# A change to a kernel

A Trainium2 kernel in Tile. Each change is traced through the code before it is run; then its result is given, and at the end why.

## The inputs

From the reference program:

~~~python
D_MODEL = 2048
BATCH = 1
SEQ = 256
DEPTH = 1
DEC_BATCH = 8
DEC_SEQ = 8
PAST_LEN = 1024
PAGE_SIZE = 128
D_MIX = D_MODEL
D_HEAD_ATT = 64
D_ATT = D_MIX // 4
H_ATT = D_ATT // D_HEAD_ATT
Q_BLOCK = 128
D_SSD = D_MIX // 2
P_SSD = 64
H_SSD = D_SSD // P_SSD
G_SSD = 2
E_SSD = H_SSD // G_SSD
N_SSD = 128
SSD_CONV_W = 4
SSD_CONV_DIM = D_SSD + 2 * G_SSD * N_SSD
SSD_CHUNK = 128
C_CONF = D_MIX - D_ATT - D_SSD
CONF_W = 31
D_FF = 128 * ((8 * D_MODEL // 3 + 127) // 128)
FFN_CONV_W = 3
D_IN = 3 * D_ATT + D_SSD + SSD_CONV_DIM + H_SSD + 2 * C_CONF
EPS = 1e-6
kernel_name = "hybrid_stickbreak_ssd_conformer_step"
_first_inputs = setup_inputs
_narrow_inputs = setup_inputs
~~~

The reference program's inputs, by name, type and shape:

~~~text
x_prompt: float32 [1, 256, 2048]
x_sample: float32 [8, 8, 2048]
cache_k: float32 [1, 80, 128, 8, 64]
cache_v: float32 [1, 80, 128, 8, 64]
state_ssm: float32 [1, 8, 16, 64, 128]
state_ssd_conv: float32 [1, 8, 3, 1536]
state_conf_conv: float32 [1, 8, 30, 512]
state_ffn_conv: float32 [1, 8, 2, 5504]
page_table: int32 [8, 8]
norm_mix_g: float32 [1, 2048]
w_in: float32 [1, 2048, 5136]
att_logit_bias: float32 [1, 8]
att_norm_g: float32 [1, 512]
ssd_conv_w: float32 [1, 4, 1536]
ssd_conv_b: float32 [1, 1536]
ssd_dt_bias: float32 [1, 16]
ssd_a_log: float32 [1, 16]
ssd_d: float32 [1, 16]
ssd_norm_g: float32 [1, 1024]
conf_conv_w: float32 [1, 31, 512]
conf_conv_b: float32 [1, 512]
conf_ln_g: float32 [1, 512]
conf_ln_b: float32 [1, 512]
w_out: float32 [1, 2048, 2048]
norm_ffn_g: float32 [1, 2048]
w_up: float32 [1, 2048, 11008]
ffn_conv_w: float32 [1, 3, 5504]
ffn_conv_b: float32 [1, 5504]
w_down: float32 [1, 5504, 2048]
norm_final_g: float32 [2048]
~~~

## The kernel

This version passes the check below. Parts that the changes do not touch are left out, as marked.

~~~python
from contextlib import ExitStack
import numpy as np
import concourse.bass as bass
import concourse.bacc as bacc
import concourse.tile as tile
from concourse import mybir
from concourse.bass_utils import run_bass_kernel_spmd
F32 = mybir.dt.float32
F32R = mybir.dt.float32r
I32 = mybir.dt.int32
U32 = mybir.dt.uint32
AF = mybir.ActivationFunctionType
ALU = mybir.AluOpType
PSUM = bass.MemoryType.PSUM
P = 128
NT = 320
NS = 64
DM = 2048
KC = 16
FC = 43
EPS = 1e-6
NEG = -32768.0
RSQ0 = float(0x5F3759DF)
PAGES = 8
POOL = 80
RAWB, HIB, KVB = 4, 3, 2
GRP = [3, 8, 8, 8, 8, 8]
TT = [(0, 64), (64, 128), (192, 128)]
COLS = [("gffn", 16), ("gfin", 16), ("gatt", 4), ("sw", 48), ("sb", 12), ("sd", 8),
        ("gssd", 8), ("cw", 124), ("cb", 4), ("clg", 4), ("clb", 4), ("fw", 129), ("fb", 43),
        ("abias", 8), ("arow", 1), ("dtb", 16), ("alog", 16)]
COFF = {}
_o = 0
# ... lines 34 to 36 left out
NCOL = _o
def body(ctx, tc, a):
    nc = tc.nc
    V, S, T, G, D = nc.vector, nc.scalar, nc.tensor, nc.gpsimd, nc.sync
    def pool(name, bufs=1, space=None):
        if space is None:
            return ctx.enter_context(tc.tile_pool(name=name, bufs=bufs))
        return ctx.enter_context(tc.tile_pool(name=name, bufs=bufs, space=space))
    cp = pool("cp")
    wp = pool("wp")
    big = pool("big")
    rot = pool("rot")
    psm = pool("psm", 2, PSUM)
    psx = pool("psx", 4, PSUM)
    ones = cp.tile([P, P], F32, name="ones")
    nc.vector.memset(ones, 1.0)
    uid = [0]
    def nm(s):
        uid[0] += 1
        return f"{s}{uid[0]}"
    def mm(out, lhsT, rhs, start=False, stop=False):
        T.matmul(out, lhsT, rhs, start=start, stop=stop, skip_group_check=True)
    def tt(e, out, x, y, op):
        e.tensor_tensor(out=out, in0=x, in1=y, op=op)
    def stt(e, out, x, s, y, op0, op1):
        if e is G:
            assert op0 == ALU.mult and s == 1.0
            return tt(e, out, x, y, op1)
        e.scalar_tensor_tensor(out=out, in0=x, scalar=s, in1=y, op0=op0, op1=op1)
    def ts(e, out, x, s1, op0, s2=None, op1=None):
        if op1 is None:
            e.tensor_scalar(out, x, s1, None, op0=op0)
        else:
            e.tensor_scalar(out, x, s1, s2, op0=op0, op1=op1)
    def act(out, x, f, bias=0.0, scale=1.0):
        S.activation(out, x, f, bias=bias, scale=scale)
    def f32(x):
        return x.bitcast(F32)
    with tc.high_priority():
        warm = psx.tile([P, 512], F32, tag="mx", name="warm")
        for i in range(9):
            mm(warm[:, 0:P], ones, ones, start=True, stop=True)
    def t10(name, dt=F32):
        return big.tile([P, 8, NT], dt, tag="T10", name=name, bufs=8)
    x0 = [t10("x0a"), t10("x0b")]
    gm = cp.tile([P, KC], F32, name="gm")
    with tc.high_priority():
        D.dma_start(out=gm, in_=a["gm"])
    def xload(c, n):
        with tc.high_priority():
            D.dma_start(out=x0[c // 8][:, c % 8:c % 8 + n, :], in_=a["x"][:, c:c + n, :])
    with tc.high_priority():
        act(cp.tile([P, 1], F32, name="t0"), ones[:, 0:1], AF.Copy)
        raw0, lo0, hi0 = (wp.tile([P, 1024], F32 if n == "raw" else F32R, tag=n, name=nm(n), bufs=RAWB if n == "raw" else HIB)
                          for n in ("raw", "lo", "hi"))
        cut0 = [slice(0, 256), slice(256, 1024)]
        D.dma_start(out=raw0[:, cut0[0]], in_=a["w_in"][0, 0][:, cut0[0]])
        tc.keep_in_program_order(D.dma_start(out=x0[0][:, 0:1, :], in_=a["x"][:, 0:1, :]))
        tc.keep_in_program_order(D.dma_start(out=raw0[:, cut0[1]], in_=a["w_in"][0, 0][:, cut0[1]]))
        tc.keep_in_program_order(D.dma_start(out=x0[0][:, 1:2, :], in_=a["x"][:, 1:2, :]))
    cols = cp.tile([P, NCOL], F32, name="cols")
    def col(n, i=0, w=1):
        o = COFF[n][0]
        return cols[:, o + i:o + i + w]
    def wgran(src, nk, e=V):
        with tc.high_priority():
            raw = wp.tile([P, 1024], F32, tag="raw", name=nm("raw"), bufs=RAWB)
            lo = wp.tile([P, 1024], F32R, tag="lo", name=nm("lo"), bufs=HIB)
            hi = wp.tile([P, 1024], F32R, tag="hi", name=nm("hi"), bufs=HIB)
            n = nk * P
            D.dma_start(out=raw[:, :n], in_=src)
            act(hi[:, :n], raw[:, :n], AF.Copy)
            tt(e, lo[:, :n], raw[:, :n], f32(hi[:, :n]), ALU.subtract)
        return hi, lo, nk
    gens, done = [], []
    def spawn(g):
        gens.append(g)
        return g
    now = [0]
    def tick():
        now[0] += 1
        for g in list(gens):
            try:
                next(g)
            except StopIteration:
                gens.remove(g)
    def drain(*gs):
        while any(g in gens for g in gs):
            tick()
    def part(ps, gran, xh, xl, first, last):
        hi, lo, nk = gran
        for k in range(nk):
            h = hi[:, k * P:(k + 1) * P]
            l = lo[:, k * P:(k + 1) * P]
            mm(ps, h, xh[:, k, :], start=(first and k == 0))
            mm(ps, h, xl[:, k, :])
            mm(ps, l, xh[:, k, :], stop=(last and k == nk - 1))
            if k in (3, 7):
                tick()
    def mains(ps, parts):
        for i, (g, xh, xl) in enumerate(parts):
            part(ps, g, xh, xl, i == 0, i == len(parts) - 1)
    def pmain():
        return psm.tile([P, NT], F32, tag="mm", name=nm("mm"))
    def pmix(n=512):
        return psx.tile([P, n], F32, tag="mx", name=nm("mx"))
    def pav():
        return psx.tile([P, 512], F32, tag="av", name=nm("av"), bufs=2)
    def t320(n="t"):
        return rot.tile([P, NT], F32, tag="t320", name=nm(n), bufs=4)
    def rsq(ps, n, d, tag, wide=None):
# ... lines 148 to 150 left out
        else:
            v = rot.tile([P, n], F32, tag="rs_v" + tag, name=nm("v"))
            ri = rot.tile([P, n], I32, tag="rs_r" + tag, name=nm("r"))
            q = rot.tile([P, n], F32, tag="rs_q" + tag, name=nm("q"))
            r = ri.bitcast(F32)
        ts(V, v, ps, 1.0 / d, ALU.mult, EPS, ALU.add)
        V.tensor_scalar(ri, v.bitcast(I32), 1, None, op0=ALU.arith_shift_right)
        ts(V, ri, ri, -1.0, ALU.mult, RSQ0, ALU.add)
        for _ in range(3):
            tt(V, q, r, r, ALU.mult)
            stt(V, q, q, -0.5, v, ALU.mult, ALU.mult)
            stt(V, r, q, 1.5, r, ALU.add, ALU.mult)
        return r
    TS3 = [0, 64, 192]
    def tok_sum(ps, sq, start, stop):
        for i, t0 in enumerate(TS3):
            mm(ps[:, i:i + 1], sq[:, t0:t0 + P], one1, start=(start and i == 0), stop=stop)
    def tok_bcast(ps, r):
        for i, (t0, n) in enumerate(TT):
            mm(ps[:, t0:t0 + n], r[:, i:i + 1].to_broadcast([P, P]), ident[:, :n], start=(i == 0), stop=(i == 2))
    def c2(t, c):
        return t[c // 8][:, c % 8]
    def rms_sum(acc, n=1):
        ps = pmix()
        tok_sum(ps, acc, True, True)
        return rsq(ps[:, 0:3], 3, DM * n, "1")
    def rms_rows(r):
        pb = pmix()
        tok_bcast(pb, r)
        rb = rot.tile([P, NT], F32, tag="rb1", name=nm("rb"))
        V.tensor_copy(rb, pb[:, :NT])
        return rb
    xh = [t10("xha", F32R), t10("xhb", F32R)]
    xl = [t10("xla", F32R), t10("xlb", F32R)]
    def xsplit(c, n):
        with tc.high_priority():
            for c in range(c, c + n):
                act(c2(xh, c), c2(x0, c), AF.Copy, scale=gm[:, c:c + 1])
                stt(V, c2(xl, c), c2(x0, c), gm[:, c:c + 1], f32(c2(xh, c)), ALU.mult, ALU.subtract)
    first = []
    with tc.high_priority():
        act(hi0[:, cut0[0]], raw0[:, cut0[0]], AF.Copy)
        act(c2(xh, 0), c2(x0, 0), AF.Copy, scale=gm[:, 0:1])
        tt(V, lo0[:, cut0[0]], raw0[:, cut0[0]], f32(hi0[:, cut0[0]]), ALU.subtract)
        stt(V, c2(xl, 0), c2(x0, 0), gm[:, 0:1], f32(c2(xh, 0)), ALU.mult, ALU.subtract)
        act(c2(xh, 1), c2(x0, 1), AF.Copy, scale=gm[:, 1:2])
        act(hi0[:, cut0[1]], raw0[:, cut0[1]], AF.Copy)
        stt(V, c2(xl, 1), c2(x0, 1), gm[:, 1:2], f32(c2(xh, 1)), ALU.mult, ALU.subtract)
        tt(V, lo0[:, cut0[1]], raw0[:, cut0[1]], f32(hi0[:, cut0[1]]), ALU.subtract)
    first.append((hi0, lo0, 8))
    def wfirst(g):
        first.append(wgran(a["w_in"][g // 2, g % 2], 8))
    xload(2, 2)
    wfirst(1)
    xsplit(2, 2)
    wfirst(2)
    xload(4, 2)
    xsplit(4, 2)
    xload(6, 2)
    xsplit(6, 2)
    wfirst(3)
    xload(8, 4)
    xload(12, 4)
    sqt = [t10("sqa"), t10("sqb")]
    for c in range(8):
        act(c2(sqt, c), c2(x0, c), AF.Square)
    it_i = cp.tile([P, P], I32, tag="scr", name="it_i", bufs=1)
    G.iota(it_i, [[1, P]], base=0, channel_multiplier=0)
    itf = cp.tile([P, P], F32, name="itf")
    G.tensor_copy(itf, it_i)
    ip_i = cp.tile([P, 1], I32, name="ip_i")
    G.iota(ip_i, [[0, 1]], base=0, channel_multiplier=1)
    ipf = cp.tile([P, 1], F32, name="ipf")
    G.tensor_copy(ipf, ip_i)
    ident = cp.tile([P, P], F32, name="ident")
    ts(G, ident, itf, ipf, ALU.is_equal)
    identr = cp.tile([P, P], F32R, name="identr")
    ts(G, identr, itf, ipf, ALU.is_equal)
    triU = cp.tile([P, P], F32, name="triU")
    ts(G, triU, itf, ipf, ALU.is_ge)
    triS = cp.tile([P, P], F32, name="triS")
    ts(G, triS, itf, ipf, ALU.is_lt)
    mkP = cp.tile([P, P], F32R, name="mkP")
    ts(G, mkP, itf, ipf, ALU.is_ge, NEG, ALU.mult)
    mkD = cp.tile([P, P], F32R, name="mkD")
    ts(G, mkD, itf, ipf, ALU.is_lt, NEG, ALU.mult)
    one1 = ones[:, 0:1]
    zero1 = cp.tile([P, 1], F32, name="zero1")
    V.memset(zero1, 0.0)
    blk2 = cp.tile([P, 32], F32, name="blk2")
# ... lines 241 to 243 left out
    seqi = cp.tile([P, 1], I32, name="seqi")
    V.tensor_scalar(seqi, ip_i, 63, 3, op0=ALU.bitwise_and, op1=ALU.arith_shift_right)
    seqf = cp.tile([P, 1], F32, name="seqf")
    G.tensor_copy(seqf, seqi)
    smask2 = cp.tile([P, 8], F32, name="smask2")
    ts(G, smask2, itf[:, :8], seqf, ALU.is_equal)
    smask = smask2[:NS]
    same = cp.tile([NS, 8, 8], F32, name="same")
    G.tensor_copy(same, smask.unsqueeze(2).to_broadcast([NS, 8, 8]))
    samef = same.rearrange("p a b -> p (a b)")
    triU8 = cp.tile([NS, NS], F32, name="triU8")
    tt(G, triU8, triU[:NS, :NS], samef, ALU.mult)
    triS8 = cp.tile([NS, NS], F32, name="triS8")
    tt(G, triS8, triS[:NS, :NS], samef, ALU.mult)
    mk8 = cp.tile([P, NS], F32R, name="mk8")
    ts(G, mk8, itf[:, :NS], 0.0, ALU.mult)
    ts(G, mk8[:NS], triU8, 1.0, ALU.subtract, -NEG, ALU.mult)
    qi = cp.tile([P, 1], I32, name="qi")
    V.tensor_scalar(qi, ip_i, 7, None, op0=ALU.bitwise_and)
    qf = cp.tile([P, 1], F32, name="qf")
    G.tensor_copy(qf, qi)
    mkS = cp.tile([P, 8], F32, name="mkS")
    ts(G, mkS, itf[:, 0:8], qf, ALU.is_ge, NEG, ALU.mult)
    mod32 = cp.tile([P, 1], I32, name="mod32")
    V.tensor_scalar(mod32, ip_i, 31, None, op0=ALU.bitwise_and)
    modf = cp.tile([P, 1], F32, name="modf")
    G.tensor_copy(modf, mod32)
    sel16 = cp.tile([P, 16], F32, name="sel16")
    ts(G, sel16, itf[:, 0:16], modf, ALU.is_equal)
    onesr = cp.tile([P, P], F32R, name="onesr")
    half = cp.tile([P, P], F32R, name="half")
    hm2 = cp.tile([P, 8], F32, name="hm2")
    par_i = cp.tile([P, 2], I32, name="par_i")
    parf = cp.tile([P, 2], F32, name="parf")
    def g_ssdconst():
        ts(G, onesr, itf, 0.0, ALU.mult, 1.0, ALU.add)
        V.tensor_scalar(par_i[:, 0:1], ip_i, 1, None, op0=ALU.bitwise_and)
        V.tensor_scalar(par_i[:, 1:2], ip_i, 31, 1, op0=ALU.bitwise_and, op1=ALU.arith_shift_right)
        G.tensor_copy(parf, par_i)
        yield
        ts(G, half, itf, 64.0, ALU.is_ge, parf[:, 0:1], ALU.is_equal)
        ts(G, hm2, itf[:, :8], parf[:, 1:2], ALU.is_equal)
    blkT = cp.tile([P, 512], F32, name="blkT")
    def g_blkT():
        hd_i = blkT.bitcast(I32)
        G.iota(hd_i.rearrange("p (a b d) -> p a b d", a=4, b=2), [[32, 4], [1, 2], [0, 64]], base=0, channel_multiplier=0)
        yield
        V.tensor_copy(blkT, hd_i)
        ts(V, blkT, blkT, ipf, ALU.is_equal)
    wdt = cp.tile([P, KC, 32], F32, tag="scr", name="wdt", bufs=1)
    D.dma_start(out=wdt, in_=a["w_dt"])
    D.dma_start(out=cols, in_=a["cols"])
    tt(G, wdt, wdt, gm.unsqueeze(2).to_broadcast([P, KC, 32]), ALU.mult)
    pt = cp.tile([1, 64], I32, name="pt")
    D.dma_start(out=pt, in_=a["pt"])
    sst = cp.tile([P, 12, 8, 3], F32, name="sst")
    D.dma_start(out=sst, in_=a["sst"])
    sso = cp.tile([P, 12, 27], F32, name="sso")
    pq = pmix()
    def g_dtmm():
        yield
        for k in range(KC):
            q, j = k // 4, k % 4
            mm(pq[32 * j:32 * j + 32, :NT], wdt[:, k], c2(x0, k), start=(q == 0), stop=(q == 3))
    def s8(v):
        return v.rearrange("p (s t) -> p s t", s=8)
    def win(b):
        g0, g1 = [wgran(a["w_in"][b, kh], 8) for kh in range(2)]
        ps = pmain()
        mains(ps, [(g0, xh[0], xl[0]), (g1, xh[1], xl[1])])
        return ps
    def split(hi, lo, ch, src):
        act(hi[:, ch], src, AF.Copy)
        tt(V, lo[:, ch], src, f32(hi[:, ch]), ALU.subtract)
    def small(n, w=48):
        return rot.tile([P, w], F32, name=n)
# ... lines 320 to 322 left out
    acsr = rot.tile([P, NT], F32R, name="acsr")
    def g_dt():
# ... lines 325 to 332 left out
        for i in range(3):
            stt(V, dx[:, 16 * i:16 * i + 16], pdt[:, 16 * i:16 * i + 16], rt[:, i:i + 1], col("dtb", 0, 16), ALU.mult, ALU.add)
        act(de, dx, AF.Abs)
        act(de, de, AF.Exp, scale=-1.0)
        ts(V, dp, de, 2.0, ALU.add)
        V.reciprocal(dp, dp)
# ... lines 339 to 341 left out
        for k in (15, 13, 11, 9, 7, 5, 3):
            stt(V, dp, dp, 1.0 / k, ds2, ALU.add, ALU.mult)
        stt(V, dp, dp, 1.0, de, ALU.add, ALU.mult)
        ts(V, dx, dx, 0.0, ALU.max)
        stt(V, dt_, dp, 2.0, dx, ALU.mult, ALU.add)
        act(ea[:, 0:16], col("alog", 0, 16), AF.Exp)
        for i in range(3):
            o = slice(16 * i, 16 * i + 16)
            stt(V, da[:, o], dt_[:, o], -1.0, ea[:, 0:16], ALU.mult, ALU.mult)
        dax = t320("dax")[:, 0:144]
        V.memset(dax, 0.0)
# ... lines 353 to 355 left out
        am = cp.tile([NS, 8, 16], F32, tag="scr", name="am", bufs=1)
        V.tensor_copy(am, smask.unsqueeze(2).to_broadcast([NS, 8, 16]))
        tt(V, am, am, da[:NS, 0:16].unsqueeze(1).to_broadcast([NS, 8, 16]), ALU.mult)
        for _ in range(3):
            yield
# ... lines 361 to 377 left out
        for i, (t0, n) in enumerate(TT):
            mm(ps[:48, t0:t0 + n], d3[:n, i], triU8 if i == 0 else triU, start=(i == 0), stop=(i == 2))
        yield
        ah = rot.tile([P, NT], F32R, tag="t320", name="ah", bufs=4)[:48]
        act(ah, ps[:48, :NT], AF.Copy)
        ts(G, acsr, itf[:, 0:1].to_broadcast([P, NT]), 0.0, ALU.mult)
        act(acsr[:32], ps[:32, :NT], AF.Copy)
        tt(V, acsr[32:48], ps[32:48, :NT], f32(ah[32:]), ALU.subtract)
    actx = ExitStack()
    ap = actx.enter_context(tc.tile_pool(name="ap", bufs=1))
    mixF = t10("mixF")
    qT, kT = mixF[:, 0:4], mixF[:, 4:8]
    att = qT
    qpad = ap.tile([P, 4, 8, 32], F32, name="qpad")
    vtok = ap.tile([P, 3, 512], F32, name="vtok")
    wTm = ap.tile([P, 8, P], F32, name="wTm")
    G.memset(wTm[NS:], 0.0)
    ws = [ap.tile([P, NS], F32, name=f"ws{i}") for i in range(2)]
    arow = col("arow")
    nrow = ap.tile([P, 1], F32, name="nrow")
    ts(V, nrow, arow, -1.0, ALU.mult)
    nab = ap.tile([P, 8], F32, name="nab")
    ts(V, nab, col("abias", 0, 8), -1.0, ALU.mult)
    selfp = ap.tile([P, 8, 9], F32, name="selfp")
    V.memset(selfp, 1.0)
    car = ap.tile([P, 4], F32, name="car")
    cpair = ap.tile([P, 4], F32, name="cpair")
    rsel = ap.tile([P, 2], F32, name="rsel")
    ts(G, rsel[:, 1:2], modf, 16.0, ALU.is_ge)
    ts(G, rsel[:, 0:1], modf, 16.0, ALU.is_lt)
    def t384(tag):
        return ap.tile([P, 384], F32, tag=tag, name=nm(tag), bufs={"m": 5, "w": 3}[tag])
    def g_v(c, vch):
        yield
        D.dma_start(out=a["o_v"][:, c], in_=vch)
        pt3 = pmix()
        for i, t0 in enumerate(TS3):
            T.transpose(pt3[:, i * P:(i + 1) * P], vch[:, t0:t0 + P], ident)
        yield
        S.copy(vtok[:, :, c * P:(c + 1) * P], pt3[:, 0:3 * P].rearrange("p (i d) -> p i d", i=3))
    def keep(z, n, nb):
        m = t384("m")[:, 0:n]
        act(m, z, AF.Sigmoid, bias=nb, scale=-1.0)
        return m
    def take(z, n, b):
        w = t384("w")[:, 0:n]
        act(w, z, AF.Sigmoid, bias=b)
        return w
    def later(cum, m, n, init):
        V.tensor_tensor_scan(out=cum[:, ::-1], data0=m[:, ::-1], data1=zero1.to_broadcast([P, n]), initial=init,
                             op0=ALU.mult, op1=ALU.add)
    gv, g_s = [], []
    def g_self():
# ... lines 431 to 436 left out
        zm, mm_ = ws
        tt(V, s8(zm), s8(zs), mkS.unsqueeze(1).to_broadcast([P, 8, 8]), ALU.add)
        act(mm_, zm, AF.Sigmoid, bias=nrow, scale=-1.0)
        act(zm, zm, AF.Sigmoid, bias=arow)
        yield
        for s in range(8):
            later(selfp[:, s, 0:8], mm_[:, 8 * s:8 * s + 8], 8, 1.0)
        sv = selfp.rearrange("p (r e) k -> p r e k", e=2)
        tt(V, cpair, sv[:, :, 0, 0], rsel[:, 0:1].to_broadcast([P, 4]), ALU.mult)
        stt(V, cpair, sv[:, :, 1, 0], rsel[:, 1:2], cpair, ALU.mult, ALU.add)
        done.append("self")
        tt(V, s8(zm), s8(zm), selfp[:, :, 1:9], ALU.mult)
# ... lines 449 to 452 left out
        yield
        tt(V, wTm[:NS], tp[:NS, 0:P].unsqueeze(1).to_broadcast([NS, 8, P]), smask.unsqueeze(2).to_broadcast([NS, 8, P]), ALU.mult)
    pos = {}
    def pages(pr, hf, after=None):
        pu = pt[0:1].rearrange("p (s g) -> p s g", s=8)[:, 2 * pr:2 * pr + 2, 2 * hf:2 * hf + 2]
        if after is not None:
            q = ap.tile([1, 2, 2], I32, tag="pu", name=nm("pu"), bufs=2)
            V.scalar_tensor_tensor(out=q, in0=after[0:1, 0:4].bitcast(I32).rearrange("p (s g) -> p s g", s=2), scalar=0, in1=pu,
                                   op0=ALU.bitwise_and, op1=ALU.bitwise_or)
            pu = q
        with tc.high_priority(offset=10 ** 7):
            return [D.value_load(pu[0:1, e, j:j + 1], min_val=0, max_val=POOL - 1) for e in range(2) for j in range(2)]
    def load(regs):
        t = ap.tile([P, 4, 1024], F32, tag="kv", name=nm("kv"), bufs=KVB)
        with tc.high_priority(offset=10 ** 7):
            for j, r in enumerate(regs):
                D.dma_start(out=t[:, j], in_=a["ckv"][bass.ds(r, 1)].rearrange("a p n -> (a p) n"))
        return t
    def worker(prs, t0, lag, cyc):
        units = [(pr, hf) for pr in prs for hf in (3, 2, 1, 0)]
        kv = load(pages(*units[0]))
        def until(t):
            while now[0] < t:
                yield
        for n, (pr, hf) in enumerate(units):
# ... lines 478 to 480 left out
            po = [pos[gr][:, (2 * (pr % 2) + e) * P:(2 * (pr % 2) + e + 1) * P] for e in range(2)]
            yield from until(t0 + cyc * n if n else t0 - 5)
            z = pmix()[:, 0:256]
            for e in range(2):
                for c in range(4):
                    mm(z[32 * c:32 * c + 32, :], qpad[:, c, 2 * pr + e], kv[:, 2 * e:2 * e + 2, c * P:(c + 1) * P], start=(e == 0), stop=(e == 1))
            yield
            m = keep(z, 256, nrow)
            w = take(z, 256, arow)
            if n + 1 < len(units):
                regs = pages(*units[n + 1], m)
# ... lines 492 to 495 left out
            cum = ap.tile([P, 386], F32, tag="cum", name=nm("cum"), bufs=2)
# ... lines 497 to 509 left out
            for e in range(2):
                for j in range(2):
                    for c in range(4):
                        mm(po[e][32 * c:32 * c + 32, :], wT[:, j * P + 32 * c:j * P + 32 * c + 32], kv[:, 2 * e + j, 512 + c * P:512 + (c + 1) * P],
                           start=(hf == 3 and e == 0 and j == 0 and pr % 2 == 0), stop=(hf == 0 and j == 1))
            if n + 1 < len(units):
                kv = load(regs)
            if hf == 1:
                assert len(gv) == 4 and not any(g in gens for g in gv + g_s)
                for e in range(2):
                    for c in range(4):
# ... lines 521 to 541 left out
    def g_prompt(c):
# ... lines 543 to 549 left out
        for z in zz:
            mm(z[:, P:n], identr, mkP.unsqueeze(1).to_broadcast([P, 2, P]), stop=True)
        yield
        mw = []
        for i, z in enumerate(zz):
            h = 2 * c + i
            mw.append((keep(z[:, 0:n], n, nab[:, h:h + 1]), take(z[:, 0:n], n, col("abias", h))))
        yield
        for m, w in mw:
            cum = ap.tile([P, 386], F32, tag="cum", name=nm("cum"), bufs=2)
# ... lines 560 to 589 left out
    def g_prompts():
        for c in range(4):
            yield from g_prompt(c)
        done.append("prompts")
    def g_attnorm():
        b = slice(0, NS)
        asq = t320("asq")[:, 0:256].rearrange("p (c t) -> p c t", c=4)
        act(asq, att[:, :, b], AF.Square)
        for _ in range(2):
            yield
# ... lines 600 to 609 left out
        for c in range(4):
            stt(V, att[:, c, b], att[:, c, b], col("gatt", c), pb[:, NS * c:NS * c + NS], ALU.mult, ALU.mult)
    def g_attnorm_p():
        while "prompts" not in done:
# ... lines 614 to 618 left out
        for c in range(4):
            act(sq[c], att[:, c, b], AF.Square)
        for _ in range(4):
            yield
# ... lines 623 to 629 left out
        V.tensor_scalar(ri, v.bitcast(I32), 1, None, op0=ALU.arith_shift_right)
        ts(V, ri, ri, -1.0, ALU.mult, RSQ0, ALU.add)
        for _ in range(3):
            for _ in range(2):
                yield
            tt(V, q, r, r, ALU.mult)
            stt(V, q, q, -0.5, v, ALU.mult, ALU.mult)
            stt(V, r, q, 1.5, r, ALU.add, ALU.mult)
        for _ in range(5):
            yield
        for c in range(4):
            pb = pmix()
            mm(pb[:, :256], blkT[:, c * P:(c + 1) * P], r, start=True, stop=True)
            for _ in range(2):
                yield
            stt(V, att[:, c, b], att[:, c, b], col("gatt", c), pb[:, :256], ALU.mult, ALU.mult)
        done.append("attp")
    def g_att():
        g_s.append(spawn(g_self()))
        gp = spawn(g_prompts())
        spawn(g_attnorm_p())
        wk = [spawn(worker([0, 2], 35, 7, 13)), spawn(worker([1, 3], 42, 6, 13))]
        while gp in gens or any(w in gens for w in wk) or any(g in gens for g in gf):
            yield
        while "attp" not in done:
            yield
        done.append("att")
        yield from g_attnorm()
    kps = [pmain(), pmain(), pav()[:, :NT], pav()[:, :NT]]
    G.memset(qpad, 0.0)
    psq = pmix()
    def g_sqmm():
        for h in range(2):
            for _ in range(5 if h == 0 else 2):
                yield
            for k in range(8 * h, 8 * h + 8):
                q, j = k // 4, k % 4
                mm(psq[32 * j:32 * j + 32, :NT], ones[:, 0:32], c2(sqt, k), start=(q == 0), stop=(q == 3))
    for i, (k0, n) in enumerate(((0, 2), (2, 2), (4, 4), (8, 4), (12, 4))):
        if k0 == 8:
            for c in range(8, KC):
                act(c2(sqt, c), c2(x0, c), AF.Square)
            spawn(g_sqmm())
        for b in range(4):
            m = 8 // n
            if k0 == 4 and b == 2:
                xsplit(8, 4)
            if k0 == 8 and b == 0:
                xsplit(12, 4)
            g = i if n == 2 else 2 * i - 2 + b // 2
            if g >= len(first):
                wfirst(g)
            if n == 4 and b == 0:
                wfirst(g + 1) if g + 1 >= len(first) else None
            if k0 == 12 and b == 2:
                spawn(g_dtmm())
            hi, lo, _ = first[g]
            o = slice(b % m * n * P, (b % m + 1) * n * P)
            part(kps[b], (hi[:, o], lo[:, o], n), xh[k0 // 8][:, k0 % 8:k0 % 8 + n], xl[k0 // 8][:, k0 % 8:k0 % 8 + n], k0 == 0, k0 == 12)
            if k0 == 2:
                tick()
    def early(b, mid=None):
        ps = pmix()[:, :NT]
        part(ps, wgran(a["w_in"][b, 0], 8), xh[0], xl[0], True, False)
        r = mid() if mid else None
        part(ps, wgran(a["w_in"][b, 1], 8), xh[1], xl[1], False, True)
        kps.append(ps)
        return r
    def x_sum():
        s = t320("sqs")
        V.tensor_copy(s, psq[:, :NT])
        return rms_sum(s, 32)
    rt = early(4, x_sum)
    rb = early(5, lambda: rms_rows(rt))
    for c in range(4):
        with tc.high_priority():
            stt(V, qT[:, c], kps[c], 0.125, rb, ALU.mult, ALU.mult)
        for h in range(2):
            r = slice(64 * h, 64 * h + 64)
# ... lines 709 to 711 left out
    for c in range(4):
        ps = kps[4 + c] if c < 2 else win(4 + c)
        with tc.high_priority():
            tt(V, kT[:, c], ps, rb, ALU.mult)
        D.dma_start(out=a["o_k"][:, c], in_=kT[:, c])
# ... lines 717 to 724 left out
    D.dma_start(out=cs_, in_=a["cst"])
    uready, mixA = [], []
    def g_conv():
        for c in range(4):
# ... lines 729 to 731 left out
            uh = rot.tile([P, 40, 38], F32, tag="uh", name=nm("uh"), bufs=1)
# ... lines 733 to 735 left out
            D.dma_start(out=a["o_cs"][:, c], in_=cs_[:, c])
            src = up[:, c, 0:38]
            win_ = bass.AP(tensor=src.tensor, offset=src.offset, ap=[list(src.ap[0]), [8, 32], [1, 38]])
            S.copy(uh[:, 8:40], win_)
            acc = ca[:, c].rearrange("p (g t) -> p g t", t=8)
            yield
            for k in range(31):
                wk = col("cw", c * 31 + k)
                uk = uh[:, :, k:k + 8]
                if k == 0:
                    act(acc, uk, AF.Identity, bias=col("cb", c), scale=wk)
                else:
                    stt(V, acc, uk, wk, acc, ALU.mult, ALU.add)
                if k % 3 != 2:
                    yield
    def g_confnorm(cg):
# ... lines 752 to 763 left out
        for c in range(4):
            stt(V, ca[:, c], pb[:, :NT], -1.0 / 512, ca[:, c], ALU.mult, ALU.add)
            act(sg[:, c], ca[:, c], AF.Square)
            if c == 1:
                tt(V, s2, sg[:, 0], sg[:, 1], ALU.add)
# ... lines 769 to 782 left out
        for c in range(4):
            tt(V, ca[:, c], ca[:, c], pb[:, :NT], ALU.mult)
            act(sg[:, c], ca[:, c], AF.Sigmoid, bias=col("clb", c), scale=col("clg", c))
            ts(V, ca[:, c], ca[:, c], col("clg", c), ALU.mult, col("clb", c), ALU.add)
            tt(G, mixF[:, 4 + c], ca[:, c], sg[:, c], ALU.mult)
            yield
# ... lines 789 to 791 left out
        for c in range(4, 8):
            act(mixA[0][:, c], mixF[:, c], AF.Copy)
            yield
    def glu(c):
        ps = win(28 + c)
        with tc.high_priority():
            tt(V, sg[:, c], ps, rb, ALU.mult)
        act(sg[:, c], sg[:, c], AF.Sigmoid)
        ps = win(24 + c)
        u1 = t320("u1")
        with tc.high_priority():
            tt(V, u1, ps, rb, ALU.mult)
        tt(V, up[:, c, 30:286], u1[:, NS:], sg[:, c, NS:], ALU.mult)
        tt(V, us[:, c], s8(u1[:, :NS]), s8(sg[:, c, :NS]), ALU.mult)
        uready.append(c)
# ... lines 807 to 822 left out
    bc4 = rot.tile([P, 4, NT], F32, name="bc4")
    def xs(j):
        return xs8[:, j] if j < 8 else bc4[:, j - 8]
    pres = [rot.tile([P, 40, 11], F32, name=f"pre{i}") for i in range(2)]
    for pr in pres:
        G.memset(pr[:, 8, 0:3], 0.0)
    def g_xbc(j, pre):
# ... lines 830 to 834 left out
        for k in range(4):
            wk = col("sw", j * 4 + k)
            if k == 0:
                act(av, pre[:, :, 0:8], AF.Identity, bias=col("sb", j), scale=wk)
            else:
                stt(V, av, pre[:, :, k:k + 8], wk, av, ALU.mult, ALU.add)
        for _ in range(2):
            yield
# ... lines 843 to 847 left out
    def xbc(j, n):
        pre = pres[n % 2]
        G.tensor_copy(pre[:, 0:8, 0:3], sst[:, j])
        ps = win(12 + n)
        with tc.high_priority():
            tt(V, pre[:, :, 3:11], ps.rearrange("p (g t) -> p g t", t=8), rb.rearrange("p (g t) -> p g t", t=8), ALU.mult)
        xg_.append(spawn(g_xbc(j, pre)))
# ... lines 855 to 858 left out
    def g_ssd():
        while "att" not in done or gdt in gens or any(g in gens for g in xg_):
            yield
        D.dma_start(out=a["o_sc"], in_=sso)
        actx.close()
        xb = rot.tile([P, 40, 38], F32, tag="uh", name="xb", bufs=1).rearrange("p a b -> p (a b)")
# ... lines 865 to 869 left out
        sp_ = sctx.enter_context(tc.tile_pool(name="sp", bufs=1))
        Y = sp_.tile([P, 8, NT], F32, name="Y")
        spx["Y"] = Y
        btok = sp_.tile([P, 2, 256], F32, name="btok")
        cbm = [sp_.tile([NS, 2, NS], F32, name="cbm0"), sp_.tile([P, 2, P], F32, name="cbm1"), sp_.tile([P, 2, P], F32, name="cbm2")]
        def rows(t0, n, m, k, e=G):
            R = sp_.tile([P, 512], F32R, tag="R", name=nm("R"), bufs=2)
            tt(e, R.rearrange("p (h l) -> p h l", h=k), acsr[:, t0:t0 + n].bitcast(F32).unsqueeze(1).to_broadcast([P, k, n]),
               m.unsqueeze(2).to_broadcast([P, k, n]), ALU.mult)
            return R
        for g in range(2):
# ... lines 881 to 895 left out
        def heads(v):
            return v.rearrange("p (h d) -> p h d", h=8)
        def over64(v, n):
            return v.unsqueeze(2).to_broadcast([n, 8, 64])
        def tokmajor(i, g):
            t0, n = TT[i]
            f = sp_.tile([P, 512], F32, tag="xf", name=f"xf{i}_{g}", bufs=6)
            if i:
                d = sp_.tile([P, 512], F32, tag="xd", name=f"xd{i}_{g}", bufs=3)
# ... lines 905 to 911 left out
            if i == 0:
                d = xS[g]
                tt(V, heads(d[:n]), heads(p4[:n]), over64(fac[:n, 8 * g:8 * g + 8], n), ALU.mult)
                D.dma_start(out=d[NS:], in_=d[:NS])
            else:
                tt(G, heads(d[:n]), heads(f[:n]), over64(dec[:n, h8], n), ALU.mult)
            xf[i, g], xd[i, g] = f, d
        def prompt_state(g):
            yield from tokmajor(1, g)
            yield from tokmajor(2, g)
            yield
            S0[g] = sp_.tile([P, 512], F32, tag="S0", name=f"S0_{g}", bufs=2)
            ps = pmix()
            mm(ps, btok[:, 0, g * P:(g + 1) * P], xd[1, g], start=True, stop=True)
            for _ in range(2):
                yield
            S.copy(S0[g], ps)
            spawn(last_state(g))
        def last_state(g):
            so = sp_.tile([P, 512], F32, tag="xd", name=nm("so"), bufs=3)
            tt(G, heads(so), heads(S0[g]), over64(etp[:, 8 * g:8 * g + 8], P), ALU.mult)
            ps = pmix()
            mm(ps, btok[:, 1, g * P:(g + 1) * P], xd[2, g], start=True, stop=True)
            yield
            tt(V, so, so, ps, ALU.add)
            for _ in range(2):
                yield
            D.dma_start(out=a["o_sp"][:, 512 * g:512 * g + 512], in_=so)
            done.append(f"o{g}")
        def quad(qd):
            g = qd // 2
            py = pav()
            for i in (1, 2):
                t0, n = TT[i]
                R = rows(t0, n, sel16[:, 4 * qd:4 * qd + 4], 4)
# ... lines 947 to 951 left out
                if i == 2:
                    ce = sp_.tile([P, 4, P], F32, tag="E", name=nm("ce"), bufs=4)
                    act(ce, pr, AF.Exp)
                    tt(G, ce, ce, xs(10 + g)[:, t0:t0 + n].unsqueeze(1).to_broadcast([P, 4, P]), ALU.mult)
                mm(pr, identr, mkD.unsqueeze(1).to_broadcast([P, 4, P]), stop=True)
                E = sp_.tile([P, 4, P], F32, tag="E", name=nm("E"), bufs=4)
                for h in range(4):
                    hh = 16 * i + 4 * qd + h
                    act(E[:, h], pr[:, h * P:(h + 1) * P], AF.Exp, bias=nacs[:, hh:hh + 1])
                tt(V, E, E, cbm[i][:, g].unsqueeze(1).to_broadcast([P, 4, P]), ALU.mult)
                for _ in range(3):
                    yield
                for h in range(4):
# ... lines 965 to 967 left out
                    hp = slice(hl * 64, hl * 64 + 64)
                    mm(o, xf[i, g][:, hp], E[:, h], start=(i == 1 and h < 2), stop=(i == 1))
                if i == 2:
                    for h in range(4):
# ... lines 972 to 976 left out
            for c in range(2):
                j = 2 * qd + c
                stt(V, Y[:, j, NS:], xs(j)[:, NS:], col("sd", j), py[:, 256 * c:256 * c + 256], ALU.mult, ALU.add)
        ee = sp_.tile([P, 512], F32, name="ee")
        ey = sp_.tile([P, 512], F32, name="ey")
        def states(g, b):
            hs = []
            for jj in range(4):
                h0 = sp_.tile([P, 512], F32, tag="h0", name=nm("h0"), bufs=4)
                with tc.high_priority():
                    D.dma_start(out=h0, in_=a["h0"][g, 4 * b + jj])
                hs.append(h0)
            return hs
        def sample_group(g):
            hs = states(g, 0)
            yield from tokmajor(0, g)
            R = rows(0, NS, sel16[:, 8 * g:8 * g + 8], 8)
# ... lines 994 to 996 left out
            mm(pr, onesr, R, start=True)
            mm(pr, identr, mk8.unsqueeze(1).to_broadcast([P, 8, NS]), stop=True)
            yield
            E = sp_.tile([P, 4, P], F32, tag="E", name=nm("E"), bufs=4)
            Ev = E.rearrange("p a b -> p (a b)")
            for h in range(8):
                act(Ev[:NS, h * NS:(h + 1) * NS], pr[:NS, h * NS:(h + 1) * NS], AF.Exp, bias=nacs[:NS, 8 * g + h:8 * g + h + 1])
            E8 = Ev[:NS].rearrange("p (h l) -> p h l", h=8)
            tt(V, E8, E8, cbm[0][:, g].unsqueeze(1).to_broadcast([NS, 8, NS]), ALU.mult)
            for _ in range(2):
                yield
# ... lines 1008 to 1014 left out
            for b in range(2):
# ... lines 1016 to 1022 left out
                yo = sp_.tile([P, 4, P], F32, tag="E", name=nm("yo"), bufs=4).rearrange("p a b -> p (a b)")
# ... lines 1024 to 1032 left out
            for c in range(4):
                j = 4 * g + c
                stt(V, Y[:, j, :NS], xs(j)[:, :NS], col("sd", j), ey[:, j * NS:(j + 1) * NS], ALU.mult, ALU.add)
        R = rows(0, NS, hm2, 8, V)
        for _ in range(2):
# ... lines 1038 to 1042 left out
        def w1(g):
            for _ in range(10 * g):
                yield
            yield from prompt_state(g)
            yield from quad(2 * g)
            yield from quad(2 * g + 1)
            done.append(f"q{g}")
        def w2():
            for g in range(2):
                yield from sample_group(g)
                done.append(f"s{g}")
# ... lines 1054 to 1059 left out
    def zfin(j, ps):
        with tc.high_priority():
            tt(V, sz[:, j], ps, rb, ALU.mult)
# ... lines 1063 to 1066 left out
    for j in (6, 7):
        part(pz[j - 6], wgran(a["w_in"][32 + j, 0], 8), xh[0], xl[0], True, False)
    mixAh, mixAl = mixA[0], t10("mixAl", F32R)
    for c in range(4):
        act(mixAh[:, c], mixF[:, c], AF.Copy)
    for c in range(8):
        tt(V, mixAl[:, c], mixF[:, c], f32(mixAh[:, c]), ALU.subtract)
    for j in (6, 7):
        part(pz[j - 6], wgran(a["w_in"][32 + j, 1], 8), xh[1], xl[1], False, True)
        zfin(j, pz[j - 6])
    def g_silu():
        for j in range(8):
            sgz = t320("sgz")
            act(sgz, sz[:, j], AF.Sigmoid)
            tt(G, sz[:, j], sz[:, j], sgz, ALU.mult)
            yield
# ... lines 1083 to 1085 left out
    def g_ynorm(g):
        while f"q{g}" not in done or f"s{g}" not in done or gz in gens:
            yield
        Y = spx["Y"]
        mixY[g] = t10(f"mixY{g}", F32R)
        sa = t320("sa")
        for c in range(4):
            j = 4 * g + c
            tt(V, Y[:, j], Y[:, j], sz[:, j], ALU.mult)
            act(sz[:, j], Y[:, j], AF.Square)
            if c == 1:
                tt(V, sa, sz[:, j - 1], sz[:, j], ALU.add)
# ... lines 1098 to 1110 left out
        for c in range(4):
            j = 4 * g + c
            stt(V, sz[:, j], Y[:, j], col("gssd", j), pb[:, :NT], ALU.mult, ALU.mult)
            split(mixY[g][:, 0:4], mixY[g][:, 4:8], c, sz[:, j])
    gy = [spawn(g_ynorm(g)) for g in range(2)]
    for oc in range(KC):
        xr = t320("xr")
        with tc.high_priority():
# ... lines 1119 to 1122 left out
        with tc.high_priority():
            tt(V, c2(x2, oc), xr, ps, ALU.add)
    drain(gy[0])
    for oc in range(KC):
        g0 = wgran(a["w_out"][oc, 1][:, 0:512], 4)
        ps = pmain()
        mains(ps, [(g0, mixY[0][:, 0:4], mixY[0][:, 4:8])])
        with tc.high_priority():
            tt(V, c2(x2, oc), c2(x2, oc), ps, ALU.add)
    drain(gy[1], gs_)
    spx["ctx"].close()
    fctx = ExitStack()
    fp = fctx.enter_context(tc.tile_pool(name="fp", bufs=1))
    h2h = [fp.tile([P, 8, NT], F32R, name=f"h2h{i}") for i in range(2)]
    h2l = [t10("h2la", F32R), t10("h2lb", F32R)]
    acc2 = t320("acc2")
    fst = fp.tile([P, FC, 8, 2], F32, name="fst")
    for oc in range(KC):
        if oc == 6:
            tc.keep_in_program_order(D.dma_start(out=fst, in_=a["fst"]))
        g0 = wgran(a["w_out"][oc, 1][:, 512:1024], 4)
        ps = pmain()
        mains(ps, [(g0, mixY[1][:, 0:4], mixY[1][:, 4:8])])
        xo = c2(x2, oc)
        with tc.high_priority():
            tt(V, xo, xo, ps, ALU.add)
            act(c2(h2h, oc), xo, AF.Copy, scale=col("gffn", oc))
            stt(V, c2(h2l, oc), xo, col("gffn", oc), f32(c2(h2h, oc)), ALU.mult, ALU.subtract)
        sq = t320("sq")
        act(sq, xo, AF.Square)
        if oc == 0:
            G.tensor_copy(acc2, sq)
        else:
            tt(V if oc == KC - 1 else G, acc2, sq, acc2, ALU.add)
    rbs = []
    fso = fp.tile([P, FC, 18], F32, name="fso")
    gpre = [fp.tile([P, 338], F32, name=f"gpre{i}") for i in range(3)]
    for pr in gpre:
        G.memset(pr[:, 80:82], 0.0)
    def upm(b, mid=None):
        grans = [wgran(a["w_up"][b, kh], 8) for kh in range(2)]
        ps = pmain()
        part(ps, grans[0], h2h[0], h2l[0], True, False)
        if mid:
            mid()
        part(ps, grans[1], h2h[1], h2l[1], False, True)
        return ps
    pre1 = []
    def upc(f, ab, i):
# ... lines 1172 to 1184 left out
        ac = fp.tile([P, NT], F32, tag="fac", name=nm("fac"), bufs=3)
        av = s8(ac[:, :NS])
        for k in range(3):
            wk = col("fw", f * 3 + k)
            if k == 0:
                act(ac[:, NS:], pre[:, 80:336], AF.Identity, bias=col("fb", f), scale=wk)
                act(av, pv[:, :, 0:8], AF.Identity, bias=col("fb", f), scale=wk)
            else:
                stt(V, ac[:, NS:], pre[:, 80 + k:336 + k], wk, ac[:, NS:], ALU.mult, ALU.add)
                stt(V, av, pv[:, :, k:k + 8], wk, av, ALU.mult, ALU.add)
        act(ac, ac, AF.Silu)
        tt(G, ac, ac, rb2, ALU.mult)
        ps = pre1.pop() if pre1 else upm(FC + f)
        av_ = fp.tile([P, NT], F32, tag="fav", name=nm("fav"), bufs=2)
        with tc.high_priority():
# ... lines 1200 to 1204 left out
    def g_state():
        for g in range(2):
            for k in range(2):
                ss = [2 * k, 4 + 2 * k, 2 * k + 1, 5 + 2 * k]
                bm = fp.tile([P, P], F32, tag="bm", name=nm("bm"), bufs=2)
                hs = []
                for i, s in enumerate(ss):
                    r = slice(32 * i, 32 * i + 32)
                    ts(G, bm[r], spx["bS"][r, g], smask2[r, s:s + 1], ALU.mult)
                    h0 = fp.tile([P, 512], F32, tag="h0", name=nm("h0"), bufs=6)
# ... lines 1215 to 1266 left out
    D.dma_start(out=a["o_fc"], in_=fso)
# ... lines 1268 to 1289 left out
        D.dma_start(out=a["o_y"][:, c:c + n], in_=xx)
    fctx.close()
OUTS = [("o_y", (P, KC, NT)), ("o_k", (P, 4, NT)), ("o_v", (P, 4, NT)), ("o_sp", (P, 1024)), ("o_ss", (2, 8, P, 512)),
        ("o_sc", (P, 12, 27)), ("o_cp", (P, 4, 30)), ("o_cs", (P, 4, 8, 30)), ("o_fc", (P, FC, 18))]
def chan(v):
    v = np.asarray(v)
    n = v.shape[-1] // P
    return np.moveaxis(v.reshape(v.shape[:-1] + (n, P)), -1, 0)
def blocks(w, kh):
    k, n = w.shape
    return np.ascontiguousarray(w.reshape(kh, k // kh // P, P, n // P, P).transpose(3, 0, 2, 1, 4)).reshape(n // P, kh, P, -1)
def kernel(**inputs):
    i = {k: np.asarray(v) for k, v in inputs.items()}
    A = {}
# ... lines 1304 to 1327 left out
    def cw(v):
        return chan(v).transpose(0, 2, 1).reshape(P, -1)
    def row(v):
        return np.broadcast_to(v.reshape(1, -1), (P, v.size))
# ... lines 1332 to 1340 left out
    A = {k: np.ascontiguousarray(v) for k, v in A.items()}
    nc = bacc.Bacc("TRN2", target_bir_lowering=False, num_devices=1, dynamic_dma_scratch_size=1024)
    aps = {}
    for n, v in A.items():
        aps[n] = nc.dram_tensor("in_" + n, v.shape, mybir.dt.from_np(v.dtype), kind="ExternalInput").ap()
    for n, s in OUTS:
        aps[n] = nc.dram_tensor(n, s, F32, kind="ExternalOutput").ap()
# ... lines 1348 to 1351 left out
    def toks(o, n):
        t = np.asarray(o).transpose(2, 1, 0).reshape(NT, n)
        return np.ascontiguousarray(t[NS:]), np.ascontiguousarray(t[:NS])
# ... lines 1355 to 1357 left out
    def rows(o):
        o = np.asarray(o)
        return np.ascontiguousarray(np.moveaxis(o, 0, -1))
# ... lines 1361 to 1376 left out
~~~

## The check

Each version is built for the chip and then run in the instruction-level simulator with its race detector on. The run must end, and the outputs must be finite and agree with the reference within bounds. A version can fail by a data race, a semaphore race, a deadlock, NaN or inf, wrong values, a read of memory that it has not written, or a refusal by the build. The simulator fills memory that was never written with NaN and refuses most reads of bytes that still belong to an earlier tile. Tile gives a tile its slot at its first write; tiles of one tag take their slots in the order in which the code first writes them, while other ready work may be reordered; a deadlock over slots is found when the kernel is built.

## Change 1, to the kernel above

~~~diff
--- before.py
+++ after.py
@@ -57,19 +57,19 @@
     def mm(out, lhsT, rhs, start=False, stop=False):
         T.matmul(out, lhsT, rhs, start=start, stop=stop, skip_group_check=True)
     def tt(e, out, x, y, op):
-        e.tensor_tensor(out=out, in0=x, in1=y, op=op)
+        return e.tensor_tensor(out=out, in0=x, in1=y, op=op)
     def stt(e, out, x, s, y, op0, op1):
         if e is G:
             assert op0 == ALU.mult and s == 1.0
             return tt(e, out, x, y, op1)
-        e.scalar_tensor_tensor(out=out, in0=x, scalar=s, in1=y, op0=op0, op1=op1)
+        return e.scalar_tensor_tensor(out=out, in0=x, scalar=s, in1=y, op0=op0, op1=op1)
     def ts(e, out, x, s1, op0, s2=None, op1=None):
         if op1 is None:
             e.tensor_scalar(out, x, s1, None, op0=op0)
         else:
             e.tensor_scalar(out, x, s1, s2, op0=op0, op1=op1)
     def act(out, x, f, bias=0.0, scale=1.0):
-        S.activation(out, x, f, bias=bias, scale=scale)
+        return S.activation(out, x, f, bias=bias, scale=scale)
     def f32(x):
         return x.bitcast(F32)
     with tc.high_priority():
@@ -82,15 +82,18 @@
     gm = cp.tile([P, KC], F32, name="gm")
     with tc.high_priority():
         D.dma_start(out=gm, in_=a["gm"])
+    head = [True]
+    def pin(i):
+        return tc.keep_in_program_order(i) if head[0] else i
     def xload(c, n):
         with tc.high_priority():
-            D.dma_start(out=x0[c // 8][:, c % 8:c % 8 + n, :], in_=a["x"][:, c:c + n, :])
+            pin(D.dma_start(out=x0[c // 8][:, c % 8:c % 8 + n, :], in_=a["x"][:, c:c + n, :]))
     with tc.high_priority():
         act(cp.tile([P, 1], F32, name="t0"), ones[:, 0:1], AF.Copy)
         raw0, lo0, hi0 = (wp.tile([P, 1024], F32 if n == "raw" else F32R, tag=n, name=nm(n), bufs=RAWB if n == "raw" else HIB)
                           for n in ("raw", "lo", "hi"))
         cut0 = [slice(0, 256), slice(256, 1024)]
-        D.dma_start(out=raw0[:, cut0[0]], in_=a["w_in"][0, 0][:, cut0[0]])
+        pin(D.dma_start(out=raw0[:, cut0[0]], in_=a["w_in"][0, 0][:, cut0[0]]))
         tc.keep_in_program_order(D.dma_start(out=x0[0][:, 0:1, :], in_=a["x"][:, 0:1, :]))
         tc.keep_in_program_order(D.dma_start(out=raw0[:, cut0[1]], in_=a["w_in"][0, 0][:, cut0[1]]))
         tc.keep_in_program_order(D.dma_start(out=x0[0][:, 1:2, :], in_=a["x"][:, 1:2, :]))
@@ -104,9 +107,9 @@
             lo = wp.tile([P, 1024], F32R, tag="lo", name=nm("lo"), bufs=HIB)
             hi = wp.tile([P, 1024], F32R, tag="hi", name=nm("hi"), bufs=HIB)
             n = nk * P
-            D.dma_start(out=raw[:, :n], in_=src)
-            act(hi[:, :n], raw[:, :n], AF.Copy)
-            tt(e, lo[:, :n], raw[:, :n], f32(hi[:, :n]), ALU.subtract)
+            pin(D.dma_start(out=raw[:, :n], in_=src))
+            pin(act(hi[:, :n], raw[:, :n], AF.Copy))
+            pin(tt(e, lo[:, :n], raw[:, :n], f32(hi[:, :n]), ALU.subtract))
         return hi, lo, nk
     gens, done = [], []
     def spawn(g):
@@ -185,18 +188,18 @@
     def xsplit(c, n):
         with tc.high_priority():
             for c in range(c, c + n):
-                act(c2(xh, c), c2(x0, c), AF.Copy, scale=gm[:, c:c + 1])
-                stt(V, c2(xl, c), c2(x0, c), gm[:, c:c + 1], f32(c2(xh, c)), ALU.mult, ALU.subtract)
+                pin(act(c2(xh, c), c2(x0, c), AF.Copy, scale=gm[:, c:c + 1]))
+                pin(stt(V, c2(xl, c), c2(x0, c), gm[:, c:c + 1], f32(c2(xh, c)), ALU.mult, ALU.subtract))
     first = []
     with tc.high_priority():
-        act(hi0[:, cut0[0]], raw0[:, cut0[0]], AF.Copy)
-        act(c2(xh, 0), c2(x0, 0), AF.Copy, scale=gm[:, 0:1])
-        tt(V, lo0[:, cut0[0]], raw0[:, cut0[0]], f32(hi0[:, cut0[0]]), ALU.subtract)
-        stt(V, c2(xl, 0), c2(x0, 0), gm[:, 0:1], f32(c2(xh, 0)), ALU.mult, ALU.subtract)
-        act(c2(xh, 1), c2(x0, 1), AF.Copy, scale=gm[:, 1:2])
-        act(hi0[:, cut0[1]], raw0[:, cut0[1]], AF.Copy)
-        stt(V, c2(xl, 1), c2(x0, 1), gm[:, 1:2], f32(c2(xh, 1)), ALU.mult, ALU.subtract)
-        tt(V, lo0[:, cut0[1]], raw0[:, cut0[1]], f32(hi0[:, cut0[1]]), ALU.subtract)
+        pin(act(hi0[:, cut0[0]], raw0[:, cut0[0]], AF.Copy))
+        pin(act(c2(xh, 0), c2(x0, 0), AF.Copy, scale=gm[:, 0:1]))
+        pin(tt(V, lo0[:, cut0[0]], raw0[:, cut0[0]], f32(hi0[:, cut0[0]]), ALU.subtract))
+        pin(stt(V, c2(xl, 0), c2(x0, 0), gm[:, 0:1], f32(c2(xh, 0)), ALU.mult, ALU.subtract))
+        pin(act(c2(xh, 1), c2(x0, 1), AF.Copy, scale=gm[:, 1:2]))
+        pin(act(hi0[:, cut0[1]], raw0[:, cut0[1]], AF.Copy))
+        pin(stt(V, c2(xl, 1), c2(x0, 1), gm[:, 1:2], f32(c2(xh, 1)), ALU.mult, ALU.subtract))
+        pin(tt(V, lo0[:, cut0[1]], raw0[:, cut0[1]], f32(hi0[:, cut0[1]]), ALU.subtract))
     first.append((hi0, lo0, 8))
     def wfirst(g):
         first.append(wgran(a["w_in"][g // 2, g % 2], 8))
@@ -212,8 +215,6 @@
     xload(8, 4)
     xload(12, 4)
     sqt = [t10("sqa"), t10("sqb")]
-    for c in range(8):
-        act(c2(sqt, c), c2(x0, c), AF.Square)
     it_i = cp.tile([P, P], I32, tag="scr", name="it_i", bufs=1)
     G.iota(it_i, [[1, P]], base=0, channel_multiplier=0)
     itf = cp.tile([P, P], F32, name="itf")
@@ -291,13 +292,8 @@
         V.tensor_copy(blkT, hd_i)
         ts(V, blkT, blkT, ipf, ALU.is_equal)
     wdt = cp.tile([P, KC, 32], F32, tag="scr", name="wdt", bufs=1)
-    D.dma_start(out=wdt, in_=a["w_dt"])
-    D.dma_start(out=cols, in_=a["cols"])
-    tt(G, wdt, wdt, gm.unsqueeze(2).to_broadcast([P, KC, 32]), ALU.mult)
     pt = cp.tile([1, 64], I32, name="pt")
-    D.dma_start(out=pt, in_=a["pt"])
     sst = cp.tile([P, 12, 8, 3], F32, name="sst")
-    D.dma_start(out=sst, in_=a["sst"])
     sso = cp.tile([P, 12, 27], F32, name="sso")
     pq = pmix()
     def g_dtmm():
@@ -395,9 +391,7 @@
     ws = [ap.tile([P, NS], F32, name=f"ws{i}") for i in range(2)]
     arow = col("arow")
     nrow = ap.tile([P, 1], F32, name="nrow")
-    ts(V, nrow, arow, -1.0, ALU.mult)
     nab = ap.tile([P, 8], F32, name="nab")
-    ts(V, nab, col("abias", 0, 8), -1.0, ALU.mult)
     selfp = ap.tile([P, 8, 9], F32, name="selfp")
     V.memset(selfp, 1.0)
     car = ap.tile([P, 4], F32, name="car")
@@ -667,15 +661,20 @@
                 mm(psq[32 * j:32 * j + 32, :NT], ones[:, 0:32], c2(sqt, k), start=(q == 0), stop=(q == 3))
     for i, (k0, n) in enumerate(((0, 2), (2, 2), (4, 4), (8, 4), (12, 4))):
         if k0 == 8:
-            for c in range(8, KC):
-                act(c2(sqt, c), c2(x0, c), AF.Square)
             spawn(g_sqmm())
+        if k0 == 8:
+            for t_, n_ in ((wdt, "w_dt"), (cols, "cols"), (pt, "pt"), (sst, "sst")):
+                pin(D.dma_start(out=t_, in_=a[n_]))
+            tt(G, wdt, wdt, gm.unsqueeze(2).to_broadcast([P, KC, 32]), ALU.mult)
         for b in range(4):
             m = 8 // n
+            if k0 == 4 and b == 0:
+                xsplit(8, 4)
             if k0 == 4 and b == 2:
-                xsplit(8, 4)
+                xsplit(12, 4)
             if k0 == 8 and b == 0:
-                xsplit(12, 4)
+                for c in range(KC):
+                    act(c2(sqt, c), c2(x0, c), AF.Square)
             g = i if n == 2 else 2 * i - 2 + b // 2
             if g >= len(first):
                 wfirst(g)
@@ -688,6 +687,9 @@
             part(kps[b], (hi[:, o], lo[:, o], n), xh[k0 // 8][:, k0 % 8:k0 % 8 + n], xl[k0 // 8][:, k0 % 8:k0 % 8 + n], k0 == 0, k0 == 12)
             if k0 == 2:
                 tick()
+    head[0] = False
+    ts(V, nrow, arow, -1.0, ALU.mult)
+    ts(V, nab, col("abias", 0, 8), -1.0, ALU.mult)
     def early(b, mid=None):
         ps = pmix()[:, :NT]
         part(ps, wgran(a["w_in"][b, 0], 8), xh[0], xl[0], True, False)
~~~

### Trace

1. Hunks in order.
 - `tt`, `stt` and `act` now return the instruction.
 - `head`/`pin` are added; `xload` and the first `raw0` DMA are pinned on the sync queue.
 - `wgran` pins its DMA, `hi` activation and `lo` subtract (tags `raw` 4 slots, `hi`/`lo` 3 slots each).
 - `xsplit` and the eight opening splits are pinned.
 - Squares of chunks 0..7 leave the preamble.
 - The DMAs of `wdt` (tag `scr`, one slot), `cols`, `pt`, `sst` and the gm scaling leave the preamble.
 - `nrow` and `nab` are no longer written at their allocation.
 - The granule loop receives those DMAs at `k0 == 8`, moves `xsplit(8,4)` to `k0 == 4, b == 0` and `xsplit(12,4)` to `b == 2`, and does all 16 squares at `k0 == 8, b == 0`.
 - After the loop come `head[0] = False`, `nrow` and `nab`.

2. Return values. The old `tt` ended in a bare call, so `pin` would have received None; now `return e.tensor_tensor(...)`, `return e.scalar_tensor_tensor(...)` and `return S.activation(...)` supply what the call gives. `pin` runs `tc.keep_in_program_order(i)`, already applied to DMA results. Its use on Scalar and Vector instructions is new. No printed line shows whether it accepts them; nothing consumes its result. `head` is defined before `xload` and before the first call of `wgran`, so the name exists.

3. Can pinning close a cycle over `hi`/`lo` slots? Pinned Scalar order is: hi0 first part, xh0, xh1, hi0 second part, hi1, xh2, xh3, hi2, xh4, xh5, xh6, xh7, hi3, then xh8 and on. hi3 is the fourth tile in three slots, so it waits for hi0's last reader. Those readers are the matmuls of trip `i=0`, `g=0`, b=0..3, which the code issues later. They read hi0, lo0, chunks 0 and 1 of xh and xl. Every one of those writes is pinned before hi3 on Scalar or before lo3 on Vector. Even if the dependency were taken over all of `xha`, chunks 2..7 precede hi3 too. `xsplit(8,4)` sits behind hi3, but trip 0 reads no chunk of `xhb`.

4. Same question for the PE side. Ahead of trip 0 on TensorE are only the nine warm matmuls on `ones`. The destinations are `kps`: two `mm` banks and two `av` banks, all fresh. `part` with nk=2 never reaches `k in (3, 7)`, so no generator gets in during trip 0. The wait of hi3 is therefore satisfiable.

5. Middle and last trips. At `k0=4`, g = 2,2,3,3 and `len(first)` is 4, so no granule is made. At `k0=8`, g=4: `wfirst(4)`, then `wfirst(5)`. hi4 takes hi1's slot, freed by trip `k0=2`; hi5 takes hi2's, freed by `k0=4`, b=0,1. At `k0=12`, hi6 needs hi3 (k0=4, b=2,3) and hi7 needs hi4 (k0=8, b=0,1). All these readers are issued before the write that waits. For `raw`: raw4 needs raw0, read by hi0 and lo0 only, both pinned earlier; raw7 needs raw3, read by hi3 and lo3. The sync queue order x8, x12, wdt, cols, pt, sst, raw4 waits on nothing behind it.

6. Are the split chunks written before use? Chunks 8..11 are first read by trip `k0=8` and 12..15 by `k0=12`; both splits are now issued in `k0=4`. x0b's loads `xload(8,4)` and `xload(12,4)` are issued before the loop. The variable `c` in the square loop at `b == 0` shadows nothing that `part` uses: its arguments are `b`, `k0`, `n`, `m`, `g`. The DMA loop uses `t_` and `n_`, so `n` remains 4.

7. The `scr` slot, with one buffer: it_i, wdt, am. it_i is read by `G.tensor_copy(itf, it_i)`, issued long before. The wdt DMA now comes at `k0=8`, still the second first-write; am is written in `g_dt`, which needs `rt`, made by `early(4, x_sum)` after the loop. A pinned wdt DMA waits for a GpSimd copy that depends only on an iota; this ends. The scaling `tt(G, wdt, ...)` follows the DMA in the code, and `gm` was loaded at the top. `g_dtmm`, the reader, is spawned at `k0=12, b=2` and yields first, so its matmuls come at the b=3 tick, after both writes.

8. Does anything read `cols`, `pt` or `sst` before `k0=8`? `arow = col("arow")` only forms a view. `xsplit` scales with `gm`, not `cols`. Ticks occur from `k0=2` on; among the generators whose bodies need no q/k results are `g_ssdconst` and `g_blkT`, which read `itf`, `ip_i`, `ipf`, `parf`. Where they are spawned is left out, but neither names `cols`. `g_dt` reads `col("dtb")` along with `rt`. `pt` is read in `pages`, under `worker`, spawned by `g_att`; `sst` in `xbc`. `rt` and `xbc` follow the loop in the printed parts; where `g_att` is spawned is left out.

9. `nrow` and `nab`: readers are `g_self`, `worker` and `g_prompt`, which work on `qpad`, `kT` and results after `rb`. The writes stand right after the loop, before `early`, and read `cols` after its DMA in code order, so Tile gives them the wait. Both are single [128, w] tiles with unchanged space.

10. Squares against `g_sqmm`. It is spawned at `k0=8` before the squares are written in the code. No generator runs at spawn; the first `tick` comes inside `part` at k=3 of b=0, after the 16 activations, and `g_sqmm` yields five times anyway. Ticks at `k0=8` and `k0=12` are 4+4: call 6 issues chunks 0..7, call 8 issues 8..15. `x_sum` reads `psq` in the middle of `early(4)`, after both.

11. Tag `T10`, eight slots: x0a, x0b, xha, xhb, xla, xlb, sqa, sqb fill it exactly, in whatever order they are first written. The ninth, `mixF`, is written at `stt(V, qT[:, c], ...)` after the loop and both `early` calls. By then the squares, `g_dtmm` and `g_sqmm` have been issued, so a release exists and needs nothing of mixF. No read of another tile's bytes arises.

12. PSUM: `mx` has warm, pq, psq, then the early tiles, in the old order; start flags of pq and psq are untouched. The squares are ordinary-priority Scalar work beside high-priority splits; they read only x0, and a stalled granule activation lets ready work that is not pinned behind it pass.

13. Weighing. The riskiest new ordering is hi3 pinned ahead of `xsplit(8,4)` while waiting on trip 0; it is closed because trip 0 reads only chunks 0 and 1, pinned ahead. The riskiest moved access is `cols`, closed by `nrow`/`nab` standing after the DMA. The residue is how `keep_in_program_order` treats compute instructions, and the unseen spawns. Arithmetic is unchanged, so the forecast is a pass.

Verdict before the run: it passes the check (chance of passing: 88 in 100).

### Result

The version passed the check.

## Why change 1 passed

A near version read memory that it had not written, or went out of bounds:

~~~text
RuntimeError: Attempt to read data for sbuf tensor cols_98 (id: 14) accessed memory that's uninitialized
~~~

From that version to this one:

~~~diff
--- before.py
+++ after.py
@@ -216,6 +216,4 @@
     xload(12, 4)
     sqt = [t10("sqa"), t10("sqb")]
-    for c in range(8):
-        act(c2(sqt, c), c2(x0, c), AF.Square)
     it_i = cp.tile([P, P], I32, tag="scr", name="it_i", bufs=1)
     G.iota(it_i, [[1, P]], base=0, channel_multiplier=0)
@@ -394,7 +392,5 @@
     arow = col("arow")
     nrow = ap.tile([P, 1], F32, name="nrow")
-    ts(V, nrow, arow, -1.0, ALU.mult)
     nab = ap.tile([P, 8], F32, name="nab")
-    ts(V, nab, col("abias", 0, 8), -1.0, ALU.mult)
     selfp = ap.tile([P, 8, 9], F32, name="selfp")
     V.memset(selfp, 1.0)
@@ -666,6 +662,4 @@
     for i, (k0, n) in enumerate(((0, 2), (2, 2), (4, 4), (8, 4), (12, 4))):
         if k0 == 8:
-            for c in range(8, KC):
-                act(c2(sqt, c), c2(x0, c), AF.Square)
             spawn(g_sqmm())
         if k0 == 8:
@@ -675,8 +669,11 @@
         for b in range(4):
             m = 8 // n
+            if k0 == 4 and b == 0:
+                xsplit(8, 4)
             if k0 == 4 and b == 2:
-                xsplit(8, 4)
+                xsplit(12, 4)
             if k0 == 8 and b == 0:
-                xsplit(12, 4)
+                for c in range(KC):
+                    act(c2(sqt, c), c2(x0, c), AF.Square)
             g = i if n == 2 else 2 * i - 2 + b // 2
             if g >= len(first):
@@ -692,4 +689,6 @@
                 tick()
     head[0] = False
+    ts(V, nrow, arow, -1.0, ALU.mult)
+    ts(V, nab, col("abias", 0, 8), -1.0, ALU.mult)
     def early(b, mid=None):
         ps = pmix()[:, :NT]
~~~

The change moves the load of `cols` from the preamble into the `k0 == 8` trip of the granule loop, as `pin(D.dma_start(out=t_, in_=a[n_]))`. The easiest thing to break was an early reader of `cols`. `arow = col("arow")` only forms a view, but `ts(V, nrow, arow, -1.0, ALU.mult)` and `ts(V, nab, col("abias", 0, 8), -1.0, ALU.mult)` read its bytes. In this version both stand after `head[0] = False`, behind the load in code order, so Tile records a read after a write and makes Vector wait.

The near version already had the late load but kept both `ts` lines at the allocation of `nrow` and `nab`. There the read is traced before any write, so no dependency can make it wait for the data. Its message names `cols_98` as uninitialized. The first such read is likely the `nrow` line, since the message names only the tensor. In the kernel before the change, the preamble load `D.dma_start(out=cols, in_=a["cols"])` stood ahead of both.

The other moves keep writer before reader too. The early splits use `gm`. The 16 squares are traced before the first tick that advances `g_sqmm`. `hi3` waits only for the `k0 == 0` trip, whose inputs are pinned earlier.

On a chip. No chip run of this version is shown, and a pass in the simulator leaves that open.

The trace in hindsight. The forecast was right. Step 9 decided it, with step 13 naming the `cols` order; the near run confirms that this was the live risk. One false detail, step 12: "warm, pq, psq" is only the allocation order. `psq` is first written at `g_sqmm`'s sixth call (`k0 == 12`, b=1), and `pq` at the b=3 tick, so the first-write order is `warm`, `psq`, `pq`; the change leaves it so. The counts of slots, granules and ticks in steps 3, 5, 10 and 11 hold on recount. Step 2 left open whether `keep_in_program_order` accepts compute instructions; the pass settles that it does here. Step 8 rested on unseen spawns; the pass shows that no harmful early reader ran.

To carry over. When a load is moved later in a Tile kernel, list every instruction that reads its tile, through aliases such as `arow` too, and check that each is traced after the load; a view alone reads nothing. The rule comes from the code order and the near version's message.
